# A change to a kernel

A Trainium2 kernel in raw Bass. Each change is traced through the code before it is run; then its result is given, and at the end why.

## The inputs

From the reference program:

~~~python
D_MODEL = 1024
BATCH = 1
SEQ = 256
DEPTH = 1
N_HEADS_A = 8
HEAD_DIM = 64
WIDTH_A = N_HEADS_A * HEAD_DIM
IDX_HEADS = 8
IDX_DIM = 64
TOPK_MAX = 256
N_HEADS_B = 8
WIDTH_B = N_HEADS_B * HEAD_DIM
N_BUCKETS = 32
MAX_DISTANCE = 128
PEER_HEADS = 8
N_KEYS = 128
N_EXPERTS = N_KEYS * N_KEYS
PEER_QDIM = 256
PEER_HALF = PEER_QDIM // 2
PEER_TOPK = 16
Q_BLOCK = 128
TOK_CHUNK = 128
EPS = 1e-6
IN_SPLIT_SIZES = (WIDTH_A, WIDTH_A, WIDTH_A,
                  IDX_HEADS * IDX_DIM, IDX_DIM, IDX_HEADS,
                  WIDTH_B, WIDTH_B, WIDTH_B,
                  D_MODEL, D_MODEL)
IN_WIDTH = 3 * WIDTH_A + IDX_HEADS * IDX_DIM + IDX_DIM + IDX_HEADS + 3 * WIDTH_B + 2 * D_MODEL
MEM_LEN = 256
CONV_CH = D_MODEL // 4
MOBA_WIDTH = D_MODEL // 2
N_MOBA_HEADS = MOBA_WIDTH // HEAD_DIM
GLA_WIDTH = D_MODEL // 4
N_GLA_HEADS = 4
GLA_DV = GLA_WIDTH // N_GLA_HEADS
GLA_DK = GLA_DV // 2
GLA_KEY_WIDTH = N_GLA_HEADS * GLA_DK
GLA_GATE_RANK = 16
GLA_CHUNK = 64
def setup_inputs(seed=0):
    out = dict(first_inputs(seed))
    for name, value in second_inputs(seed + 1).items():
        if name != "x":
            out[name + "_2"] = value
    return out
def setup_inputs(seed=0):
    import zlib
    import numpy as np
    out = dict(_drawn_inputs(seed))
    spreads = {}
    factors = {'b_ada': 3.869,
     'norm1_g': 3.13,
     'norm2_g': 2.907,
     'sc_conv_b_2': 6.102,
     'gla_b_gate_2': 8.0,
     'gla_norm_g_2': 4.015,
     'norm_xattn_g_2': 8.0,
     'norm_mem_g_2': 7.302,
     'ffn_conv_b_2': 23.552,
     'norm_ffn_g_2': 8.0}
    for name, (base, spread) in spreads.items():
        noise = np.random.default_rng([zlib.crc32(name.encode()), seed]).standard_normal(out[name].shape)
        drawn = base * np.exp(spread * noise) if base else spread * noise
        out[name] = __import__('jax').numpy.asarray(drawn.astype(out[name].dtype))
    for name, factor in factors.items():
        out[name] = (out[name] * factor).astype(out[name].dtype)
    return out
~~~

## The kernel

This version passes the check below. Parts that the changes do not touch are left out, as marked.

~~~python
import math
from contextlib import ExitStack
import numpy as np
import concourse.bass as bass
from concourse import mybir
from concourse.alu_op_type import AluOpType as ALU
ACT = mybir.ActivationFunctionType
F32 = mybir.dt.float32
U32 = mybir.dt.uint32
F32R = mybir.dt.float32r
F16 = mybir.dt.float16
AX = mybir.AxisListType.X
T = 256
# ... lines 14 to 26 left out
    def wait_ge(self, sem, v):
        if self.met.get(id(sem), 0) < v:
            self.e.wait_ge(sem, v)
            self.met[id(sem)] = v
class Tally:
    def __init__(self, sem):
        self.sem = sem
# ... lines 34 to 41 left out
    def start(self, steps):
        self.left.append(steps)
# ... lines 44 to 52 left out
def tri3(ap, n):
    return ap.rearrange("p (a b) -> p a b", a=n)
class Plan:
    def __init__(self):
        self.units = []
        self.part = {}
        self.at = {}
    def add(self, name, n, where, kind="split"):
        for _ in range(n):
# ... lines 62 to 67 left out
        turn, last, uses = {}, {}, {}
        self.slot, self.use, self.slot_prev = [0] * n, [0] * n, [None] * n
        for i, (_, _, where, _) in enumerate(self.units):
# ... lines 71 to 75 left out
    def buffers(self, ring_of, lead_of, late, free):
# ... lines 77 to 79 left out
        last, at, hi, raw = {}, {}, 0, 0
        order, newest, before = {}, None, ()
        for i, (_, _, _, kind) in enumerate(self.units):
# ... lines 83 to 113 left out
        for i, (_, _, _, k) in enumerate(self.units):
# ... lines 115 to 161 left out
def stream_plan():
    P = Plan()
# ... lines 164 to 167 left out
        for _ in range(k):
# ... lines 169 to 182 left out
    PQ0, U0, PA0, UP0, QI0 = P.at["w_pq", 0], P.at["u", 0], P.at["w_pa", 0], P.at["w_up", 0], P.at["w_qi", 0]
# ... lines 184 to 188 left out
    def lead_of(i):
        return 0 if i < QI0 - 1 else 4 if QA0 - 2 <= i < PA0 else 3 if i < PQ0 - 1 else 2 if i < XK0 - 2 else 3 if i < XL0 else 4 if i < XL0 + 2 else 5 if i < UP0 else 6
    P.buffers(ring_of, lead_of, {QI0 + 2: QI0 + 1}, (7,))
    first = [P.at[nm, j] for nm in ("w_pq", "w2_xq") for j in range(2)] + list(range(UP0, UP0 + 4))
    O0, DN6 = P.at["w2_o", 0], P.at["w_dn", 6]
    busy = [P.at["v", 92], P.at["v", 95], UP0 + 4]
# ... lines 195 to 201 stand in the diff
        return (PQ0 <= i < U0 + TB0 and i % 2 == 0) or (i >= U0 + TB0 + 64 and i % 3 == 0)
    P.lows(on_pool)
    P.products(
        [("lin", "w_qi", 4, 8), ("one", "w_ki"), ("lin", "w_qb", 4, 8), ("lin", "w_kb", 4, 8), ("nat", "w_vb", 512),
         ("lin", "w_qa", 4, 8), ("lin", "w_ka", 4, 8), ("nat", "w_va", 512), ("lin", "w_g", 16, 8), ("lin", "w_pb", 8, 4),
         ("lin", "w_pa", 8, 4), ("lin", "w_o", 8, 8), ("lin", "w_pq", 16, 8), ("lin", "u", 128, 8)]
        + [("one", "v")] * 128 + [("one", "w2_xk")]
        + [("lin", "w2_mq", 4, 8), ("lin", "w2_mk", 4, 8), ("one", "w2_lr"), ("nat", "w2_mv", 512), ("lin", "w2_gk", 2, 8),
# ... lines 210 to 227 left out
def attention_banks():
    out = {}
    for it in range(4):
# ... lines 231 to 237 stand in the diff
ROW = (2, 3, 4, 0)
ADDS = (0, 5, 5, 2, 5, 5, 5)
SUMS = (8, 3, 3, 1, 3, 3, 3)
def square_row(q, k):
    return ROW[k % 4] if q in (0, 3) or k == 0 else (3, 4, 0)[(k - 1) % 3]
def adds_before(q):
    return sum(ADDS[:q])
def sums_before(q):
    return sum(SUMS[:q])
# ... lines 247 to 252 stand in the diff
    return 2 * ((TB0 + g) // 2)
def rows_on_act(g):
# ... lines 255 to 267 left out
def build(nc, A, out, scratch, x_kept):
    with ExitStack() as ctx:
        V, S, G, TE, SP = nc.vector, nc.scalar, nc.gpsimd, nc.tensor, nc.sync
        P = stream_plan()
        U = P.units
        EV = evac_counts()
        bank_of, att_bank = block_banks(), attention_banks()
        def sb(name, shape, dt=F32, where=ctx):
            return where.enter_context(nc.sbuf_tensor(name, shape, dt))
        def sem(name):
            return ctx.enter_context(nc.semaphore(name))
# ... lines 279 to 282 left out
        H_all = sb("H", [128, 16 + 16 * T], F32R)
        H = H_all[:, 0:16 * T].rearrange("p (z k t) -> p z k t", z=2, k=8)
# ... lines 285 to 288 left out
        rT = sb("rT", [128, 5, T])
        banks = [ctx.enter_context(nc.psum_tensor(f"bank{i}", [128, 512], F32)) for i in range(8)]
# ... lines 291 to 318 left out
        def pieces(t, *sizes):
            at, got = 0, []
# ... lines 321 to 325 left out
        ident, ones, tri_gt = cst[:, 0:128], cst[:, 128:256], cst[:, 256:384]
# ... lines 327 to 363 left out
        xkT, xv, bmm, mqT, mkT, mv, ccT, uT, ctmp, gqk, goT, gv, lrT, sc_b, gt = pieces(
# ... lines 365 to 382 left out
        slot_in = [sem(f"slot_in{i}") for i in range(13)]
        vecs_in, cst_in, x_in, oh_in, rb_in, sk_in, mem_in, bmm_in, wg_in, bg_in, gc_in = (
            sem(n) for n in ("vecs_in", "cst_in", "x_in", "oh_in", "rb_in", "sk_in", "mem_in", "bmm_in", "wg_in", "bg_in", "gc_in"))
        skew_out, skew_in, y_out = sem("skew_out"), sem("skew_in"), sem("y_out")
        hi_done, lo_v, lo_g, pe_done, ev_a, ev_v = (sem(n) for n in ("hi_done", "lo_v", "lo_g", "pe_done", "ev_a", "ev_v"))
        cond_done, ada_done, ada_sum, mod_done, mod_prep = (sem(n) for n in ("cond_done", "ada_done", "ada_sum", "mod_done", "mod_prep"))
        sq_done, sq_add, sq_sum, rt_done, nw_done, r_done, n_t, n_hi, n_lo, n_keep = (
# ... lines 390 to 395 stand in the diff
        wi_t, wi_v, x_qk, x_rel, x_c, x_ws, x_af, x_md, x_ma, x_bm = (
            sem(n) for n in ("wi_t", "wi_v", "x_qk", "x_rel", "x_c", "x_ws", "x_af", "x_md", "x_ma", "x_bm"))
        k_qk, k_abs, k_e1, k_ln, k_min, k_lb, k_lm, k_m1, k_cum, k_suf, k_e2, k_m2, k_av, k_yh, k_yl = (
            sem(n) for n in ("k_qk", "k_abs", "k_e1", "k_ln", "k_min", "k_lb", "k_lm", "k_m1", "k_cum", "k_suf", "k_e2", "k_m2", "k_av", "k_yh", "k_yl"))
        a_qk, a_l, a_mx, a_ng, a_e, a_rc, a_sc, a_tr, a_pt, a_av, a_yh, a_yl = (
            sem(n) for n in ("a_qk", "a_l", "a_mx", "a_ng", "a_e", "a_rc", "a_sc", "a_tr", "a_pt", "a_av", "a_yh", "a_yl"))
        mg_sum, mg_hi, mg_lo, pk_mm, pk_s = (sem(n) for n in ("mg_sum", "mg_hi", "mg_lo", "pk_mm", "pk_s"))
        rt_c, rt_d, rt_e, rt_f, rt_p, rt_m = (sem(n) for n in ("rt_c", "rt_d", "rt_e", "rt_f", "rt_p", "rt_m"))
        x_sp, x_re = sem("x_sp"), sem("x_re")
        t_neg, t_p, t_e, t_r, t_g, t_abs, t_y, t_mm, t_out, t_cp = (
            sem(n) for n in ("t_neg", "t_p", "t_e", "t_r", "t_g", "t_abs", "t_y", "t_mm", "t_out", "t_cp"))
        c_hi, c_lo, fn_a, fn_v, fn_t, h_past = (sem(n) for n in ("c_hi", "c_lo", "fn_a", "fn_v", "fn_t", "h_past"))
        g_p, g_a, g_v, g_g = sem("g_p"), sem("g_a"), sem("g_v"), sem("g_g")
        cv_z, cv_c, cv_hi, cv_lo = sem("cv_z"), sem("cv_c"), sem("cv_hi"), sem("cv_lo")
        f_g = sem("f_g")
        f_id, f_t1, f_t2, f_e, f_x, f_hi, f_lo = (sem(n) for n in ("f_id", "f_t1", "f_t2", "f_e", "f_x", "f_hi", "f_lo"))
# ... lines 412 to 418 left out
        def evac(name, p):
            eng, n = EV[name, p]
            return (ev_a if eng == "A" else ev_v, n)
        eps = sm[:, 124:125]
        eps2, g4, gfm = sm[:, 126:127], sm[:, 128:136], sm[:, 136:144]
        def mean(q):
# ... lines 425 to 430 stand in the diff
            return gfm[:, j:j + 1] if q == 3 else vec("norm_xattn_g" if q == 4 else "norm_ffn_g", j)
        squares_sum = rT[:, 2, :]
        sq3 = tri3(fn, 8)
        def square_at(q, k):
            return sq3[:, k - 4, :] if q == 3 and k >= 4 else rT[:, square_row(q, k), :]
        def bias_a(h, t, W):
            a = 0 if t == 0 else 128
            return bm3[:, h:h + 3:2, a:a + W]
        def bias_m(h, t, W):
            a = 0 if t == 0 else 128
            return bmm3[:, h:h + 3:2, a:a + W]
        def lanes(t, n):
            return [t[:, z * 512:(z + 1) * 512] for z in range(n)]
        ATT_A = dict(heads=8, i0=0, l0=0, q=qa3, k=ka3, v=va3, bias=bias_a, nk=lambda t: t + 1, L=lanes(sc_a, 4), PT=lanes(sc_a[:, 2048:3072], 2), Y=Ya, y0=0)
        ATT_M = dict(heads=8, i0=8, l0=8, q=tri3(mqT, 4), k=tri3(mkT, 4), v=tri3(mv, 2), bias=bias_m, nk=lambda t: t + 1, L=lanes(sc_b, 4), PT=lanes(sc_b[:, 2048:3072], 2), Y=Ym, y0=2)
# ... lines 446 to 451 stand in the diff
        def tensor_program(t):
            jobs = Jobs()
            freed = [None] * 8
            st = {"pos": 0, "ada": 0, "sum": 0}
            def mm(o, l, r, start, stop):
                return TE.matmul(o, l, r, start=start, stop=stop, skip_group_check=True)
# ... lines 458 to 461 left out
            def claim(b):
                if freed[b]:
                    t.wait_ge(*freed[b])
                return banks[b]
# ... lines 466 to 494 left out
            def lin(name, ncols, rhs, need, kt=8, conc=3, after_block=None, after_unit=None, both=False, order=range(8), alone=0, begin=0):
# ... lines 496 to 542 left out
            def lin_nat(name, lhs, need, width):
                b2 = [bank_of[name, 0], bank_of[name, 1]]
                kk = UNIT // width
                for c in range(8 // kk):
                    wh, wl = unit(name)
                    for b in b2:
                        claim(b)
                    for ki in range(kk):
                        k = c * kk + ki
                        need(k)
                        w = slice(ki * width, (ki + 1) * width)
                        for tt in range(2):
                            last = mm3(banks[b2[tt]][:, 0:width], lhs(k, tt), (wh[:, w], wl[:, w]), k == 0, k == 7)
                    last.then_inc(pe_done, 1)
                for tt in range(2):
                    freed[b2[tt]] = evac(name, tt)
            def one(name, rhs, need, p=0):
                wh, wl = unit(name)
                b = bank_of[name, p]
                claim(b)
                for k in range(8):
                    need(k)
                    last = mm3(banks[b][:, 0:T], (wh[:, k * 128:(k + 1) * 128], wl[:, k * 128:(k + 1) * 128]), rhs(k), k == 0, k == 7)
                last.then_inc(pe_done, 1)
                freed[b] = evac(name, p)
            def of(X):
                return lambda k: (X[:, 0, k, :], X[:, 1, k, :])
            def of_t(X):
# ... lines 571 to 577 stand in the diff
                claim(7)
                t.wait_ge(cst_in, 16)
                t.wait_ge(sq_add, adds_before(q) + 5)
                sum_up(q, squares_sum, True, False)
                for k in (6, 7):
                    t.wait_ge(sq_done, 8 * q + k + 1)
                    sum_up(q, rT[:, square_row(q, k), :], False, k == 7)
                freed[7] = (r_done, q + 1) if q in (4, 6) else (n_t, 8 * scaled_before(q) + 8)
            def attend(att, need, need_v=None):
                y_banks = (2, 3)
                its = items(att)
                i0, l0, vN = att["i0"], att["l0"], att["v"]
                def scores(p):
# ... lines 591 to 594 left out
                    for i in range(2):
                        for it in two:
                            pair, tt, par = its[it]
                            W = 128 * att["nk"](tt)
                            rows = slice(64 * par, 64 * par + 64)
                            b, h = att_bank[i0 + it, "s"], 4 * pair + par + 2 * i
                            last = mm(banks[b][:, i * 256:i * 256 + W], att["q"][rows, h // 2, tt * 128:(tt + 1) * 128],
                                      att["k"][rows, h // 2, 0:W], True, True)
                            if i == 1:
                                last.then_inc(a_qk, 1)
                                freed[b] = (a_l, l0 + it + 1) if att["bias"] else (a_e, 2 * (i0 + it + 1))
                def turned(it):
                    pair, tt, par = its[it]
# ... lines 608 to 618 stand in the diff
                    two = (2 * p, 2 * p + 1)
                    nk = att["nk"](its[2 * p][1])
                    if p % 2 == 0:
                        for b in y_banks:
                            claim(b)
                    if need_v:
                        need_v()
                    t.wait_ge(a_pt, i0 + 2 * p + 2)
                    for i in range(2):
                        for k in range(nk):
                            for it in two:
                                pair, tt, par = its[it]
                                _, PT, _ = lane(att, it)
# ... lines 632 to 686 left out
            mh = normed(0)
            lin("w_qi", 4, hk, mh, both=True)
            one("w_ki", hk, mh)
            def index_steps():
# ... lines 691 to 698 left out
                for tt in range(2):
                    W = 128 * (tt + 1)
# ... lines 701 to 917 left out
            for k in (6, 7):
                first_units(k)
# ... lines 920 to 937 stand in the diff
                t.wait_ge(bg_in, 16)
                for tt in range(2):
# ... lines 940 to 945 left out
                o = claim(7)
                t.wait_ge(gc_in, 16)
                t.wait_ge(g_v, GV["la"])
# ... lines 949 to 957 stand in the diff
                        t.wait_ge(g_p, h + 1)
# ... lines 959 to 964 left out
                t.wait_ge(g_a, GA["at"] + 1)
# ... lines 966 to 970 left out
                t.wait_ge(*evac("w2_gv", 1))
# ... lines 972 to 991 left out
                t.wait_ge(g_a, GA["sq"])
# ... lines 993 to 999 stand in the diff
            lin("w2_ch", 2, hk, mh)
            lin("w2_cb", 2, hk, mh)
            lin("w2_go", 2, hk, mh)
# ... lines 1003 to 1013 left out
            for j in range(2):
                one("w2_xq", hk, lambda k: t.wait_ge(un_lo, 8 + k + 1), j)
            def need_x():
                t.wait_ge(*evac("w2_xq", 1))
                t.wait_ge(*evac("w2_xl", 0))
            values = memory_values()
            fill(values, 1)
            work = attend(ATT_X, need_x, lambda: t.wait_ge(*evac("w2_xv", 0)))
# ... lines 1022 to 1029 left out
            lin("w2_xo", 8, of(Ym), lambda k: t.wait_ge(a_yl, 8 + k + 1), kt=2)
# ... lines 1031 to 1049 left out
            lin("w_dn", 8, of(act_t), lambda k: t.wait_ge(f_lo, k + 1), kt=22)
            total(6)
            assert st["pos"] == len(U)
        def scalar_program(s):
            jobs = Jobs()
            st = {"pos": 0}
            def splits():
                for m in P.hi_at[st["pos"]]:
# ... lines 1058 to 1064 left out
                    S.copy(buf(m)[0], slots[P.slot[m]]).then_inc(hi_done, 1)
# ... lines 1066 to 1072 left out
            def units(name, n, conc=3):
                for _ in range(n):
                    unit(name, conc)
# ... lines 1076 to 1078 left out
            def copy_out(name, p, dst, width=512, rows=128):
                S.copy(dst, take_out(name, p)[0:rows, 0:width]).then_inc(ev_a, 1)
# ... lines 1081 to 1084 left out
            def nat_copy(name, dst, width):
                units(name, 8 * width // UNIT)
                for tt in range(2):
                    copy_out(name, tt, dst[:, tt * width:(tt + 1) * width], width)
            def root_table():
                S.activation(sm[:, 125:126], eps, ACT.Abs_reciprocal_sqrt)
            def square(q, k, src):
                if k == 0 and q:
# ... lines 1093 to 1099 stand in the diff
                    elif q == 3:
                        s.wait_ge(fn_t, 4)
# ... lines 1102 to 1104 left out
            def high(q, j):
                both, n = unscaled(q)
                s.wait_ge(c_half, 4)
                S.activation(both[:, 0, j, :], xT[:, j, :], ACT.Identity, scale=gain_of(q, j)).then_inc(un_hi, 1)
# ... lines 1109 to 1118 left out
            def root(q):
                if q == 3:
# ... lines 1121 to 1125 left out
                    S.activation(rT[:, 1, :], mean(q), ACT.Abs_reciprocal_sqrt).then_inc(rt_done, 1)
# ... lines 1127 to 1131 left out
                S.activation(rT[:, 1, :], mean(q), ACT.Abs_reciprocal_sqrt, bias=eps).then_inc(rt_done, 1)
            def hi_of(i):
                return MH[:, 0, :, :] if i == 2 else H[:, 0, :, :]
            def norm_steps(i, shift=None):
                for j in range(8):
                    tmp, hi = rT[:, ROW[j % 4], :] if i else xs3[:, j, :], hi_of(i)[:, j, :]
                    s.wait_ge(n_t, 8 * scaled_before(i) + j + 1)
                    if shift:
                        S.activation(hi, tmp, ACT.Identity, bias=shift(j)).then_inc(n_hi, 1)
                    else:
                        S.copy(hi, tmp).then_inc(n_hi, 1)
# ... lines 1143 to 1146 left out
            def attend(att, first_need):
                its = items(att)
                i0 = att["i0"]
                def exps(it):
                    pair, tt, par = its[it]
                    W = 128 * att["nk"](tt)
                    L, _, stt = lane(att, it)
                    if att["bias"]:
                        s.wait_ge(a_mx, i0 + it + 1)
                        src, scale = L[:, :, 0:W], 1.0
                    else:
                        s.wait_ge(a_ng, it + 1)
                        src, scale = tri3(banks[att_bank[i0 + it, "s"]][:, :], 2)[:, :, 0:W], 0.125
                    for i in range(2):
                        S.activation(L[:, i, 0:W], src[:, i, :], ACT.Exp, bias=stt[:, i:i + 1], scale=scale,
                                     accum_out=stt[:, 4 + i:5 + i]).then_inc(a_e, 1)
                def turned(it):
# ... lines 1164 to 1175 stand in the diff
                        for i in range(2):
                            j = att["y0"] + 2 * (it // 4) + i
                            S.copy(att["Y"][:, 0, j, :], banks[2 + i][:, 0:T]).then_inc(a_yh, 1)
                n = len(its)
                for k in range(n + 4):
                    if att["bias"]:
                        if k % 2 and 0 <= k - 3 < n:
                            turned(k - 3)
                            turned(k - 2)
                    elif 0 <= k - 2 < n:
                        turned(k - 2)
                    if k < n:
                        exps(k)
                    if 0 <= k - 3 < n:
                        heads_out(k - 3)
                    yield
# ... lines 1192 to 1201 left out
            def bias_tables(heads):
                for h in heads:
                    s.wait_ge(b_mm, h + 1)
                    S.copy(sg[:, 384 * h:384 * h + 384], banks[bias_bank[h]][:, 0:384]).then_inc(b_cp, 1)
# ... lines 1206 to 1217 left out
            S.copy(wk, o[:, 0:T]).then_inc(ev_a, 1)
            for par in range(2):
                S.copy(kiT[64 * par:64 * par + 64, :], o[0:64, 0:T]).then_inc(ev_a, 1)
            def index_steps():
                yield
                q = 0
                for tt in range(2):
                    W = 128 * (tt + 1)
# ... lines 1226 to 1228 left out
                    for g in range(2):
                        for par in range(2):
                            h = par + 4 * g
                            s.wait_ge(x_qk, q + 1)
                            S.activation(rel[:, h:h + 3:2, :], tri3(banks[index_bank[q % 4]][:, :], 2)[:, :, 0:W], ACT.Relu).then_inc(x_rel, 1)
# ... lines 1234 to 1351 left out
            def coef(i):
                s.wait_ge(t_out, 64)
                s.wait_ge(t_cp, 64)
                if ("gated", i // 2) in EV:
                    s.wait_ge(*evac("gated", i // 2))
                if i >= 8:
                    s.wait_ge(pe_done, P.unit_no[P.at["v", i - 8]])
                S.copy(cf[i % 8][0], P3[:, i, :]).then_inc(c_hi, 1)
            for i in range(4):
                if i < 3:
                    s.wait_ge(h_past, i + 1)
                else:
                    s.wait_ge(pe_done, P.unit_no[P.at["u", 127]])
# ... lines 1365 to 1388 left out
            for i in (1, 3):
                S.copy(fn[:, i * 512:(i + 1) * 512], banks[i][:, :]).then_inc(fn_a, 1)
# ... lines 1391 to 1406 left out
            unit("w2_mq")
            s.wait_ge(r_done, 4)
            S.activation(rT[:, 1, :], banks[7][:, 0:T], ACT.Abs_reciprocal_sqrt, bias=eps).then_inc(rt_done, 1)
            S.dma_start(bmm3, A["bmm"]).then_inc(bmm_in, 16)
            S.dma_start(gt[0:16, 1280:1408], A["w_gate"]).then_inc(wg_in, 16)
            S.dma_start(gt[0:1, 1408:1536], A["b_gate"]).then_inc(bg_in, 16)
            S.dma_start(gt[:, 1536:1792], A["gcst"]).then_inc(gc_in, 16)
# ... lines 1414 to 1427 stand in the diff
                S.activation(la, la, ACT.Exp, scale=-1.0).then_inc(g_a, 1)
                s.wait_ge(g_a, 2)
# ... lines 1430 to 1433 left out
                S.copy(bT, banks[7][:, 0:256]).then_inc(g_a, 1)
# ... lines 1435 to 1437 left out
                for c in range(4):
# ... lines 1439 to 1447 stand in the diff
                yield
                s.wait_ge(g_p, 7)
                S.copy(keN, banks[6][:, 0:256]).then_inc(g_a, 1)
# ... lines 1451 to 1453 left out
                for pr in range(2):
                    s.wait_ge(g_p, 11 + pr)
                    S.copy(oT[:, pr, :], banks[6 + pr][:, 0:256]).then_inc(g_a, 1)
# ... lines 1457 to 1461 left out
                yield
                yield
# ... lines 1464 to 1469 stand in the diff
            units("w2_ch", 2)
            units("w2_cb", 2)
            s.wait_ge(*evac("w2_cb", 0))
            S.copy(flat(Ym[:, 0, 0:2, :]), ctmp).then_inc(cv_hi, 1)
# ... lines 1474 to 1505 left out
            def ffn_steps(c):
# ... lines 1507 to 1513 left out
                S.copy(act_t[:, 0, c, :], e).then_inc(f_hi, 1)
# ... lines 1515 to 1534 left out
        def vector_program(v):
# ... lines 1536 to 1591 left out
            def units(name, n, conc=3):
                for _ in range(n):
                    unit(name, conc)
# ... lines 1595 to 1598 left out
            def newton(y, ms, out, last, e=EPS):
                nw.up(V.scalar_tensor_tensor(out=out, in0=ms, scalar=e, in1=y, op0=ALU.add, op1=ALU.mult))
                v.wait_ge(nw.sem, nw.n)
                nw.up(V.tensor_tensor(out, out, y, ALU.mult))
                v.wait_ge(nw.sem, nw.n)
                V.scalar_tensor_tensor(out=out, in0=out, scalar=3.0, in1=y, op0=ALU.subtract, op1=ALU.mult).then_inc(last, 1)
            def root(q):
                v.wait_ge(rt_done, q + 1 if q < 4 else q + 2)
                newton(rT[:, 1, :], mean(q), recip(q), r_done, 0.0 if q == 3 else EPS)
                v.wait_ge(r_done, q + 1)
            def norm_steps(i, src, gain, shift=None):
# ... lines 1610 to 1622 stand in the diff
                    pass
            def low(q, tiles):
                both, n = unscaled(q)
                for j in tiles:
                    v.wait_ge(un_hi, n + j + 1)
                    V.scalar_tensor_tensor(out=both[:, 1, j, :], in0=xT[:, j, :], scalar=gain_of(q, j), in1=both[:, 0, j, :].bitcast(F32),
                                           op0=ALU.mult, op1=ALU.subtract).then_inc(un_lo, 1)
# ... lines 1630 to 1641 left out
            def attend(att, first_need):
                its = items(att)
                i0, l0 = att["i0"], att["l0"]
                def soft(it):
                    pair, tt, par = its[it]
                    W = 128 * att["nk"](tt)
                    L, _, stt = lane(att, it)
                    L = L[:, :, 0:W]
                    o = tri3(banks[att_bank[i0 + it, "s"]][:, :], 2)[:, :, 0:W]
                    v.wait_ge(a_qk, i0 + it + 1)
                    if it >= 4:
                        v.wait_ge(a_tr, i0 + it - 3)
                        v.wait_ge(a_e, 2 * (i0 + it - 3))
                    else:
                        first_need()
                    if att["bias"]:
# ... lines 1658 to 1660 left out
                        V.tensor_reduce(stt[:, 0:2], L, AX, ALU.max, negate=True).then_inc(a_mx, 1)
                    else:
                        V.tensor_reduce(stt[:, 2:4], o, AX, ALU.max).then_inc(a_mx, 1)
                        v.wait_ge(a_mx, i0 + it + 1)
                        V.tensor_scalar(stt[:, 0:2], stt[:, 2:4], -0.125, None, ALU.mult).then_inc(a_ng, 1)
                def weigh(it):
                    pair, tt, par = its[it]
                    W = 128 * att["nk"](tt)
                    L, _, stt = lane(att, it)
                    v.wait_ge(a_e, 2 * (i0 + it + 1))
                    V.reciprocal(stt[:, 6:8], stt[:, 4:6]).then_inc(a_rc, 1)
                    v.wait_ge(a_rc, i0 + it + 1)
                    for i in range(2):
                        V.tensor_scalar(L[:, i, 0:W], L[:, i, 0:W], stt[:, 6 + i:7 + i], None, ALU.mult).then_inc(a_sc, 1)
                def heads_out(it):
                    if it % 4 == 3:
                        for i in range(2):
# ... lines 1678 to 1680 left out
                            V.tensor_tensor(att["Y"][:, 1, j, :], banks[2 + i][:, 0:T], att["Y"][:, 0, j, :].bitcast(F32), ALU.subtract).then_inc(a_yl, 1)
# ... lines 1682 to 1735 left out
            def index_steps():
# ... lines 1737 to 1739 left out
                for tt in range(2):
                    W = 128 * (tt + 1)
# ... lines 1742 to 2015 left out
            def coef(i):
                hi, lo = cf[i % 8]
                v.wait_ge(c_hi, i + 1)
                V.tensor_tensor(lo, P3[:, i, :], hi.bitcast(F32), ALU.subtract).then_inc(c_lo, 1)
# ... lines 2020 to 2031 left out
            v.wait_ge(pe_done, P.unit_no[P.at["v", 127]])
# ... lines 2033 to 2055 left out
                V.tensor_tensor(tri3(mqT[:, p * 512:(p + 1) * 512], 2), tri3(take_out("w2_mq", p), 2),
                                s2.rearrange("p (a t) -> p a t", a=1).broadcast_to((128, 2, T)), ALU.mult).then_inc(ev_v, 1)
# ... lines 2058 to 2062 left out
            def keep_steps():
                yield
                v.wait_ge(rt_done, 5)
                newton(rT[:, 1, :], banks[7][:, 0:T], banks[7][:, T:2 * T], kp_done)
# ... lines 2067 to 2070 left out
                keep(range(4, 8), lambda j: vec("final_g", j))
            jobs.start(keep_steps())
# ... lines 2073 to 2080 stand in the diff
                gq, gk = gqk[:, 0:256], gqk[:, 256:512]
                oF, sqg = gt[:, 2048:2560], gt[:, 0:512]
# ... lines 2083 to 2088 stand in the diff
                v.wait_ge(g_v, 1)
                v.wait_ge(g_a, 3)
# ... lines 2091 to 2099 stand in the diff
                V.tensor_tensor(en, gk, en, ALU.mult).then_inc(g_v, 1)
                V.tensor_tensor(kend, gk, kend, ALU.mult).then_inc(g_v, 1)
# ... lines 2102 to 2126 left out
                V.scalar_tensor_tensor(out=rr, in0=t_, scalar=3.0, in1=sqg, op0=ALU.subtract, op1=ALU.mult).then_inc(g_v, 1)
# ... lines 2128 to 2131 left out
                v.wait_ge(*evac("w2_go", 0))
                V.tensor_tensor(oF, oF, goT, ALU.mult).then_inc(g_v, 1)
                yield
# ... lines 2135 to 2140 stand in the diff
            units("w2_ch", 2)
            o = take_out("w2_ch", 0)
            v.wait_ge(*evac("w2_cc", 0))
            V.tensor_tensor(uv[:, :, 2:258], tri3(o[:, :], 2), tri3(ccT, 2), ALU.mult).then_inc(ev_v, 1)
            cc = Tally(cv_c)
            def conv_steps():
                v.wait_ge(*evac("w2_ch", 0))
                v.wait_ge(cv_z, 1)
                for j in range(2):
                    c_ = ctmp[:, j * 256:(j + 1) * 256]
                    cc.up(V.tensor_scalar(c_, uv[:, j, 2:258], vec("sc_w", 4 + j), vec("sc_b", j), ALU.mult, ALU.add))
                    for tap in (1, 0):
                        v.wait_ge(cc.sem, cc.n)
# ... lines 2154 to 2158 left out
            v.wait_ge(cc.sem, cc.n)
# ... lines 2160 to 2162 left out
            V.tensor_tensor(flat(Ym[:, 1, 0:2, :]), ctmp, flat(Ym[:, 0, 0:2, :]).bitcast(F32), ALU.subtract).then_inc(cv_lo, 1)
# ... lines 2164 to 2197 left out
            V.tensor_copy(rT[:, 1, :], recip(5)).then_inc(r_kept, 1)
            for _ in scaled:
                pass
            def ffn_steps(c):
# ... lines 2202 to 2225 left out
                V.tensor_tensor(act_t[:, 1, c, :], e, act_t[:, 0, c, :].bitcast(F32), ALU.subtract).then_inc(f_lo, 1)
            for c in range(22):
                units("w_up", 2 if c < 21 else 1, 6)
                if c == 0:
                    o = tri3(take_out("w_up", 0), 2)
                    v.wait_ge(r_kept, 2)
                    V.tensor_tensor(o, o, rT[:, 1, :].rearrange("p (a t) -> p a t", a=1).broadcast_to((128, 2, T)), ALU.mult).then_inc(f_r, 1)
# ... lines 2233 to 2242 left out
        def gpsimd_program(g):
            jobs = Jobs()
            st = {"pos": 0}
            def units(n):
                for _ in range(n):
                    for m in P.lo_at[st["pos"]]:
                        if P.lo_pool[m]:
                            hi, lo = buf(m)
                            g.wait_ge(hi_done, P.hi_no[m])
                            G.tensor_tensor(lo, slots[P.slot[m]], hi.bitcast(F32), ALU.subtract).then_inc(lo_g, 1)
                    st["pos"] += 1
                    jobs.step()
            def all_units(name):
                units(P.part[name])
            def add_steps(q):
                acc = squares_sum
                for k in range(1, ADDS[q] + 1):
# ... lines 2260 to 2262 left out
                    G.tensor_tensor(acc, acc if k > 1 else rT[:, square_row(q, 0), :], rT[:, square_row(q, k), :], ALU.add).then_inc(sq_add, 1)
                    yield
            def adds(q):
# ... lines 2266 to 2272 stand in the diff
                    g.wait_ge(n_hi, 8 * scaled_before(i) + j + 1)
                    G.tensor_tensor(lo, tmp, hi, ALU.subtract).then_inc(n_lo, 1)
# ... lines 2275 to 2293 left out
            for tt in range(2):
                W = 128 * (tt + 1)
# ... lines 2296 to 2305 left out
            def masked(heads):
                for h in heads:
                    G.tensor_tensor(bm3[:, h, 0:128], bm3[:, h, 256:384], madd[:, 0:128], ALU.add).then_inc(x_bm, 1)
                    g.wait_ge(x_bm, 2 * h + 1)
                    G.tensor_tensor(bm3[:, h, 128:384], bm3[:, h, 128:384], madd[:, 128:384], ALU.add).then_inc(x_bm, 1)
            masked(range(2))
            g.wait_ge(cst_in, 16)
            for w in range(2):
# ... lines 2314 to 2329 stand in the diff
            jobs.start(add_steps(2))
            units(8)
# ... lines 2332 to 2337 left out
            for i in range(2):
                g.wait_ge(sq_done, 8 * 3 + 2 * i + 2)
                G.tensor_tensor(sq3[:, 4 + i, :], rT[:, square_row(3, 2 * i), :], rT[:, square_row(3, 2 * i + 1), :], ALU.add).then_inc(sq_add, 1)
# ... lines 2341 to 2344 left out
            def gla_steps():
# ... lines 2346 to 2348 left out
                for h in range(4):
                    g.wait_ge(g_a, GA["at"] + h % 2 + 1)
# ... lines 2351 to 2443 left out
def lay_out(i):
# ... lines 2445 to 2457 left out
    A["w_o"] = tiles(f["w_out"][0], 8, 2)
    A["w_pq"] = tiles(f["peer_wq"][0], 8, 2)
# ... lines 2460 to 2467 left out
    A["w2_mq"], A["w2_mk"], A["w2_mv"] = tiles(p2[3], 8, 2), tiles(p2[4], 8, 2), rows(p2[5], 512)
    A["w2_gk"] = tiles(np.concatenate([p2[6], p2[7]], 1), 8, 2)
    A["w2_gv"], A["w2_go"] = rows(p2[8], 256), tiles(p2[9], 8, 2)
    A["w2_lr"] = tiles(pad(p2[10], 128), 8, 1)
# ... lines 2472 to 2476 left out
    def ag(a):
        x, y = a[:, :2752], a[:, 2752:]
        both = np.concatenate([x[:, :2688].reshape(-1, 21, 1, 128), y[:, :2688].reshape(-1, 21, 1, 128)], 2).reshape(-1, 5376)
# ... lines 2480 to 2520 left out
~~~

## The check

Each version is built for the chip and then run in the instruction-level simulator with its race detector on. The run must end, and the outputs must be finite and agree with the reference within bounds. A version can fail by a data race, a semaphore race, a deadlock, NaN or inf, wrong values, a read of memory that it has not written, or a refusal by the build. The simulator fills memory that was never written with NaN and refuses most reads of bytes that still belong to an earlier tile. The race detector takes semaphore waits and drains, with what follows from them, as order. Queue order serves between TensorE's matmuls and transposes, except in the row-tile case below; on another engine it does not order a compute instruction's write after an earlier compute instruction's read, whatever the distance. It also counts as data races, when nothing orders them, two engines on one PSUM bank and 32-partition quadrant, reads included; two matmuls from different row tiles of one tiling mode into one bank and quadrant; and two Pool instructions in which different Q7 cores both read or both write the same 16 partitions, the cores being counted from each operand's start partition. A wait on an engine's compute instruction covers its earlier compute instructions. Most reads of SBUF or PSUM bytes last written under another tensor's name are refused, padding included.

## Change 1, to the kernel above

~~~diff
--- before.py
+++ after.py
@@ -195,7 +195,7 @@
     def on_pool(i):
         if i in first or i in busy or O0 <= i < UP0 or i >= DN6:
             return False
-        if QI0 <= i < QI0 + 2:
+        if QI0 <= i < QI0 + 2 or PA0 + 2 <= i < PA0 + 6:
             return True
         if XK0 - 1 <= i < XK0 + 7:
             return False
@@ -231,7 +231,7 @@
         out[16 + it, "s"], out[16 + it, "t"] = 4 + it, it % 2
     for it in range(16):
         out[it, "s"] = 4 + it % 2
-        out[it, "t"] = 6 + it if it < 2 else 4 + it % 2
+        out[it, "t"] = 7 if it < 2 else 4 + it % 2
     return out
 GA = dict(bT=4, dec=11, at=11, ke=14, o=14, sq=17, rt=18, hi=19)
 GV = dict(min=1, la=3, qk=6, S=7, ms=13, lo=17)
@@ -247,6 +247,11 @@
 def scaled_before(q):
     return q - (q > 4)
 TB0 = 56
+def shared(i):
+    return i in (3, 5)
+def lows_before(q):
+    n = scaled_before(q)
+    return 8 * min(n, 3) + 4 * max(n - 3, 0)
 def gated_before(c):
     return 4 * min(max(2 * c + 2 - TB0, 0), 64)
 def taken_before(g):
@@ -390,6 +395,7 @@
             sem(n) for n in ("sq_done", "sq_add", "sq_sum", "rt_done", "nw_done", "r_done", "n_t", "n_hi", "n_lo", "n_keep"))
         sq_pair = sem("sq_pair")
         c_half, c_eps = sem("c_half"), sem("c_eps")
+        n_lv = sem("n_lv")
         un_hi, un_lo, r_kept, f_r = sem("un_hi"), sem("un_lo"), sem("r_kept"), sem("f_r")
         gf_done, s2_sum, s2_cp, z_done, kp_done = (sem(n) for n in ("gf_done", "s2_sum", "s2_cp", "z_done", "kp_done"))
         b_rep, b_mm, b_cp = sem("b_rep"), sem("b_mm"), sem("b_cp")
@@ -425,6 +431,10 @@
             return banks[2][:, 0:T] if q == 3 else banks[7][:, 0:T]
         def recip(q):
             return banks[2][:, T:2 * T] if q == 3 else rT[:, 0, :] if q == 4 else banks[7][:, T:2 * T]
+        def low_of(i, k):
+            if shared(i):
+                return (n_lo, lows_before(i) + k // 2 + 1) if k % 2 else (n_lv, 4 * (i == 5) + k // 2 + 1)
+            return n_lo, lows_before(i) + k + 1
         def unscaled(q):
             return (Ym, H, MH)[q - 3], 8 * (q - 3)
         def gain_of(q, j):
@@ -446,6 +456,8 @@
         ATT_X = dict(heads=4, i0=16, l0=16, q=tri3(xqT, 2), k=tri3(xkT, 2), v=tri3(xv, 2), bias=None, nk=lambda t: 2, L=lanes(sc_b, 4), PT=lanes(bmm, 4), Y=Ym, y0=0)
         def items(att):
             return [(pair, t, par) for pair in range(att["heads"] // 4) for t in range(2) for par in range(2)]
+        def turned_at(att, it):
+            return 128 if att["i0"] + it == 1 else 0
         def lane(att, it):
             z = it % 4
             return tri3(att["L"][z], 2), tri3(att["PT"][it % len(att["PT"])], 2), sm[:, 80 + 8 * z:88 + 8 * z]
@@ -571,7 +583,7 @@
                 return lambda k, tt: (X[:, 0, k, tt * 128:(tt + 1) * 128], X[:, 1, k, tt * 128:(tt + 1) * 128])
             hk, hkt = of(H), of_t(H)
             def normed(i):
-                return lambda k: t.wait_ge(n_lo, 8 * scaled_before(i) + k + 1)
+                return lambda k: t.wait_ge(*low_of(i, k))
             def sum_up(q, src, first, last):
                 mm(banks[7][:, 0:T], ones, src, first, last).then_inc(sq_sum, 1)
             def total(q):
@@ -608,11 +620,13 @@
                     nk = att["nk"](tt)
                     L, _, _ = lane(att, it)
                     b = att_bank[i0 + it, "t"]
-                    claim(b)
+                    o = turned_at(att, it)
+                    if not o:
+                        claim(b)
                     t.wait_ge(a_sc, 2 * (i0 + it + 1))
                     for i in range(2):
                         for k in range(nk):
-                            last = TE.transpose(banks[b][:, i * 256 + k * 128:i * 256 + k * 128 + 128], L[:, i, k * 128:(k + 1) * 128], ident)
+                            last = TE.transpose(banks[b][:, i * 256 + o + k * 128:i * 256 + o + k * 128 + 128], L[:, i, k * 128:(k + 1) * 128], ident)
                     last.then_inc(a_tr, 1)
                     freed[b] = (a_pt, i0 + it + 1)
                 def values(p):
@@ -920,18 +934,12 @@
             freed[b] = evac("w2_mq", 0)
             lin("w2_mq", 4, of(Ym), lambda k: t.wait_ge(un_lo, k + 1), begin=1)
             mh = normed(3)
-            lin("w2_mk", 4, hk, mh, both=True, alone=4)
-            one("w2_lr", hk, mh)
-            lin_nat("w2_mv", hkt, mh, 512)
-            def need_m():
-                t.wait_ge(*evac("w2_mq", 1))
-                t.wait_ge(*evac("w2_mk", 1))
-            jobs.start(attend(ATT_M, need_m, lambda: t.wait_ge(*evac("w2_mv", 1))))
             def gla_steps():
                 eb, en, kend, keN = gt[:, 512:768], gt[:, 768:1024], gt[:, 1024:1280], gt[:, 1792:2048]
                 tri64, la = gt[:, 1536:1664], gt[:, 0:256]
                 AT = sc_g[:, 0:1024].rearrange("p (h t c) -> p h t c", h=4, t=2)
                 St = bmm[:, 2048:2816].rearrange("p (c e) -> p c e", c=3)
+                yield
                 o = claim(6)
                 t.wait_ge(*evac("w2_lr", 0))
                 t.wait_ge(wg_in, 16)
@@ -949,9 +957,8 @@
                 for tt in range(2):
                     last = mm(o[:, tt * 128:(tt + 1) * 128], la[:, tt * 128:(tt + 1) * 128], tri64, True, True)
                 last.then_inc(g_p, 1)
-                yield
-                yield
-                yield
+                for _ in range(6):
+                    yield
                 t.wait_ge(g_v, GV["qk"])
                 for h in range(4):
                     if h >= 2:
@@ -993,7 +1000,14 @@
                 mm(banks[6][:, :], bd64, gt[:, 0:512], True, True).then_inc(g_p, 1)
                 freed[6] = (g_v, GV["ms"])
                 freed[7] = (g_a, GA["o"] + 2)
+            lin("w2_mk", 4, hk, mh, both=True, alone=4)
+            one("w2_lr", hk, mh)
             jobs.start(gla_steps())
+            lin_nat("w2_mv", hkt, mh, 512)
+            def need_m():
+                t.wait_ge(*evac("w2_mq", 1))
+                t.wait_ge(*evac("w2_mk", 1))
+            jobs.start(attend(ATT_M, need_m, lambda: t.wait_ge(*evac("w2_mv", 1))))
             lin("w2_gk", 2, hk, mh)
             lin_nat("w2_gv", hkt, mh, 256)
             lin("w2_cc", 2, hk, mh)
@@ -1093,7 +1107,9 @@
                     if q != 5:
                         root_table()
                     s.wait_ge(sq_sum, sums_before(q))
-                    s.wait_ge(n_lo, 8 * scaled_before(q))
+                    s.wait_ge(n_lo, lows_before(q))
+                    if q > 3:
+                        s.wait_ge(n_lv, 8 if q == 6 else 4)
                 if k >= 4:
                     if q == 0:
                         s.wait_ge(sq_sum, sums_before(q) + k - 3)
@@ -1164,12 +1180,13 @@
                     pair, tt, par = its[it]
                     W = 128 * att["nk"](tt)
                     _, PT, _ = lane(att, it)
-                    s.wait_ge(a_tr, i0 + it + 1)
+                    s.wait_ge(a_tr, i0 + it + (2 if i0 + it == 0 else 1))
                     if it >= len(att["PT"]):
                         s.wait_ge(a_av, i0 + it - len(att["PT"]) + 1)
                     else:
                         first_need()
-                    S.copy(PT[:, :, 0:W], tri3(banks[att_bank[i0 + it, "t"]][:, :], 2)[:, :, 0:W]).then_inc(a_pt, 1)
+                    o = turned_at(att, it)
+                    S.copy(PT[:, :, 0:W], tri3(banks[att_bank[i0 + it, "t"]][:, :], 2)[:, :, o:o + W]).then_inc(a_pt, 1)
                 def heads_out(it):
                     if it % 4 == 3:
                         s.wait_ge(a_av, i0 + it + 1)
@@ -1414,14 +1431,13 @@
             lin_copy("w2_mk", 4, mkT)
             unit("w2_lr")
             copy_out("w2_lr", 0, lrT[0:16, :], T, 16)
-            nat_copy("w2_mv", mv, 512)
-            jobs.start(attend(ATT_M, lambda: None))
             def gla_steps():
                 la, bT = gt[:, 0:256], gt[:, 256:512]
                 eb, en, kend, keN = gt[:, 512:768], gt[:, 768:1024], gt[:, 1024:1280], gt[:, 1792:2048]
                 oF = gt[:, 2048:2560]
                 oT = tri3(oF, 2)
                 dec = sm[:, 120:124]
+                yield
                 s.wait_ge(g_p, 1)
                 S.activation(la, banks[6][:, 0:256], ACT.Abs).then_inc(g_a, 1)
                 s.wait_ge(g_a, 1)
@@ -1439,9 +1455,8 @@
                     S.activation(kend[:, c * 64:(c + 1) * 64], bT[:, c * 64:(c + 1) * 64], ACT.Exp, scale=-1.0,
                                  bias=bT[:, c * 64 + 63:c * 64 + 64]).then_inc(g_a, 1)
                 S.activation(dec, bT[:, 63:256:64], ACT.Exp).then_inc(g_a, 1)
-                yield
-                yield
-                yield
+                for _ in range(6):
+                    yield
                 for i in range(2):
                     s.wait_ge(g_p, 5 + i)
                     S.copy(tri3(sc_g[:, 0:1024], 4)[:, i:4:2, :], tri3(banks[6 + i][:, :], 2)).then_inc(g_a, 1)
@@ -1464,6 +1479,8 @@
                 s.wait_ge(g_v, GV["lo"] - 1)
                 S.copy(flat(Ym[:, 0, 6:8, :]), oF).then_inc(g_a, 1)
             jobs.start(gla_steps())
+            nat_copy("w2_mv", mv, 512)
+            jobs.start(attend(ATT_M, lambda: None))
             lin_copy("w2_gk", 2, gqk)
             nat_copy("w2_gv", gv, 256)
             lin_copy("w2_cc", 2, ccT)
@@ -1610,13 +1627,17 @@
                 for j in range(8 if shift is None else 10):
                     if j < 8:
                         if j >= 4:
-                            v.wait_ge(n_lo, 8 * scaled_before(i) + j - 3)
+                            v.wait_ge(*low_of(i, j - 4))
                         V.scalar_tensor_tensor(out=rT[:, ROW[j % 4], :], in0=src[:, j, :], scalar=gain(j), in1=recip(i),
                                                op0=ALU.mult, op1=ALU.mult).then_inc(n_t, 1)
                     if shift is not None and j >= 2:
                         v.wait_ge(n_hi, 8 * scaled_before(i) + j - 1)
                         V.scalar_tensor_tensor(out=H[:, 1, j - 2, :], in0=rT[:, ROW[(j - 2) % 4], :], scalar=shift(j - 2),
                                                in1=H[:, 0, j - 2, :].bitcast(F32), op0=ALU.add, op1=ALU.subtract).then_inc(n_lo, 1)
+                    for k in (j - 2,) if j < 7 else (j - 1,):
+                        if shared(i) and k >= 0 and k % 2 == 0:
+                            v.wait_ge(n_hi, 8 * scaled_before(i) + k + 1)
+                            V.tensor_tensor(H[:, 1, k, :], rT[:, ROW[k % 4], :], H[:, 0, k, :].bitcast(F32), ALU.subtract).then_inc(n_lv, 1)
                     yield
             def norm(*a, **k):
                 for _ in norm_steps(*a, **k):
@@ -2073,8 +2094,6 @@
             units("w2_mq", 1)
             units("w2_mk", 4)
             unit("w2_lr")
-            units("w2_mv", 4)
-            jobs.start(attend(ATT_M, lambda: v.wait_ge(bmm_in, 16)))
             def gla_steps():
                 la, bT = gt[:, 0:256], gt[:, 256:512]
                 eb, en, kend = gt[:, 512:768], gt[:, 768:1024], gt[:, 1024:1280]
@@ -2083,6 +2102,7 @@
                 St = bmm[:, 2048:2816].rearrange("p (c e) -> p c e", c=3)
                 dec = sm[:, 120:124]
                 hm2 = gt[:, 1664:1668].rearrange("p (h o) -> p h o", o=1).broadcast_to((128, 4, 64))
+                yield
                 v.wait_ge(g_p, 1)
                 v.wait_ge(g_a, 1)
                 V.tensor_scalar(bT, banks[6][:, 0:256], 0.0, None, ALU.min).then_inc(g_v, 1)
@@ -2091,9 +2111,8 @@
                 V.tensor_tensor(la, bT, la, ALU.subtract).then_inc(g_v, 1)
                 v.wait_ge(g_v, 2)
                 V.tensor_scalar(la, la, 1.0 / 16.0, None, ALU.mult).then_inc(g_v, 1)
-                yield
-                yield
-                yield
+                for _ in range(6):
+                    yield
                 v.wait_ge(g_a, GA["dec"])
                 v.wait_ge(*evac("w2_gk", 0))
                 V.scalar_tensor_tensor(out=eb, in0=gq, scalar=32 ** -0.5, in1=eb, op0=ALU.mult, op1=ALU.mult).then_inc(g_v, 1)
@@ -2135,6 +2154,8 @@
                 v.wait_ge(g_a, GA["hi"])
                 V.tensor_tensor(flat(Ym[:, 1, 6:8, :]), oF, flat(Ym[:, 0, 6:8, :]).bitcast(F32), ALU.subtract).then_inc(g_v, 1)
             jobs.start(gla_steps())
+            units("w2_mv", 4)
+            jobs.start(attend(ATT_M, lambda: v.wait_ge(bmm_in, 16)))
             units("w2_gk", 2)
             units("w2_gv", 2)
             units("w2_cc", 2)
@@ -2266,7 +2287,7 @@
                 for _ in add_steps(q):
                     pass
             def norm_steps(i):
-                for j in range(8):
+                for j in range(1, 8, 2) if shared(i) else range(8):
                     tmp = rT[:, ROW[j % 4], :]
                     both = MH if i == 2 else H
                     hi, lo = both[:, 0, j, :].bitcast(F32), both[:, 1, j, :]
@@ -2314,16 +2335,15 @@
                 for i in range(4):
                     g.wait_ge(k_lm, 4 * w + i + 1)
                     G.tensor_tensor(diagonals(zs[i][2]), diagonals(zs[i][2]), up2, ALU.mult).then_inc(k_m1, 1)
-                if w == 0:
-                    masked(range(2, 5))
                 for i in range(4):
                     g.wait_ge(k_e2, 4 * w + i + 1)
                     G.tensor_tensor(diagonals(zs[i][1]), diagonals(zs[i][1]), up2, ALU.mult).then_inc(k_m2, 1)
                 if w == 0:
-                    masked(range(5, 8))
+                    masked(range(2, 8))
+            st["pos"] = P.at["w_pb", 0]
+            units(P.at["w_o", 2] - st["pos"])
             adds(1)
-            st["pos"] = P.at["w_o", 0]
-            all_units("w_o")
+            units(P.at["w_pq", 0] - st["pos"])
             all_units("w_pq")
             all_units("u")
             units(78)
~~~

### Trace

1. The diff, hunk by hunk.
 - `on_pool`: units PA0+2..PA0+5 get their low part from Pool.
 - `attention_banks`: the "t" bank of items 0 and 1 becomes 7; it was 6 and 7.
 - `shared`, `lows_before`, `n_lv`, `low_of`: new counts for low parts in norms 3 and 5.
 - `turned_at`: column offset 128 for item 1.
 - Tensor: `normed` uses `low_of`; `turned` skips `claim` for item 1; `gla_steps` is started before `w2_mv`, with an initial `yield` and six yields instead of three.
 - Scalar: `square` waits on `lows_before(q)` and `n_lv`; `turned` waits `a_tr` 2 for item 0; `gla_steps` moves likewise.
 - Vector: `norm_steps` writes even low tiles of H; `gla_steps` moves likewise.
 - Pool: odd tiles only in norms 3 and 5; `masked(range(2, 8))` is merged; units from `w_pb` to `w_o` 2 run before `adds(1)`.

2. Pool lows. In `lin_nat`, `kk = UNIT // width` with four units at width 512 gives UNIT = 1024. So w_pa (8 blocks of 4 k-tiles) has 4 units, and PA0+2..PA0+5 are w_pa 2, 3 and w_o 0, 1. The lead there is 3 (4 below PA0). If lows are listed at unit minus lead, the first stands at PA0-2 or PA0-1, inside w_pb. The last stands no later than PA0+5. Pool walks from `P.at["w_pb", 0]` up to `w_o` 2, then `adds(1)`, then the rest to `w_pq`. No position in w_pb..w_o is skipped or visited twice. The body of `lo_at` is left out.

3. Can Pool now block itself? Those lows wait `hi_done` for w_pa and w_o units, which belong before the output projection. `adds(1)` waits for squares of a norm after w_o, so the order follows the data. The merged `masked(range(2, 8))` comes after the w = 0 `k_m2` products. `masked(range(5, 8))` stood there already; only heads 2..4 are later. A cycle would need Vector to wait on `x_bm` for those heads ahead of work that leads to `k_e2` at w = 0. Attention A starts after w_va, whereas the k chain follows w_vb, 12 units earlier. The exact placement is left out; no printed line makes the cycle.

4. Bank 7 for items 0 and 1. Both have tt = 0, so W = 128. Item 0 writes columns 0..127 and 256..383; item 1, with o = 128, writes 128..255 and 384..511. All fit in the 512 columns and are disjoint. Item 0 claims the bank; item 1 writes after it in TensorE order, with no engine meant to read in between.
 Does Scalar read bank 7 during item 1's transposes? Its wait for item 0 is `a_tr` ≥ i0+it+2 = 2, so both transposes are complete. The Trainium skill's PSUM page makes same-bank, same-quadrant access by two engines an error, and this wait removes it. A transpose that clears written-bits is harmless, since nothing accumulates there.

5. Does the later `a_pt` 1 deadlock? Scalar runs `turned(0)` and `turned(1)` together at k = 3 and already needed `a_tr` 2 in that step. `exps(0)` and `exps(1)` precede at k = 0 and 1, so `a_sc` for item 1 can come. `values(0)` waits `a_pt` 2. The last `freed[7]` is (`a_pt`, 2), covering both copies. For i0 = 8 and 16, `turned_at` is 0 and the special wait does not apply. Item 1's read slice is `o:o + W` = 128:256 in each half, matching the write.

6. Low counts. `scaled_before` for q = 3, 4, 5, 6 is 3, 4, 4, 5, so `lows_before` is 24, 28, 28, 32. Pool makes 8 for each of the norms up to 2 that it owns (Vector makes those with a shift), then 4 for norm 3 and 4 for norm 5: 24, 28, 32. Odd tiles 1, 3, 5, 7 give `k // 2 + 1` = 1..4. Even tiles 0, 2, 4, 6 give `n_lv` 1..4 in norm 3 and 5..8 in norm 5. All match.

7. The Vector loop by hand, shift None. j = 2 makes tile 0; j = 4 tile 2; j = 6 tile 4; j = 7, through `(j - 1,)`, tile 6. j = 3 and 5 select odd k and skip.
 Row reuse: j = 4 first waits `low_of(i, 0)` = `n_lv` 1, issued at j = 2. j = 5 waits Pool's tile 1. j = 6 waits tile 2, issued at j = 4. j = 7 waits Pool's tile 3. No wait precedes its own increment. At j = 7 the wait is `n_hi` 8n+7, which needs `n_t` 8n+7, issued at j = 6.

8. Ordering of the new Vector write. It reads rT and the high part, both finished when `n_hi` for that tile is met, since Scalar waited `n_t`. The write to `H[:, 1, k, :]` comes after Scalar's write to the high half of the same tile, so earlier TensorE readers that Scalar's write follows are covered too. Operands are SBUF on full partitions, the form Pool uses, and starts share a quadrant, so the two-SBUF-input hazard is absent. Consumers wait through `normed` on `low_of`.

9. Later overwrites of rT. `square` at k = 0 waits `n_lo` 28 and `n_lv` 4 for q = 4 and 5, and 32 and 8 for q = 6. These are the totals of all preceding low readers. q = 3 needs 24 and no `n_lv`. Any other `n_lo` wait in left-out lines cannot be judged.

10. GLA timing. Old, on Vector: block A at the first gk step, block B three steps later, on the second gv unit. New, on Vector: step 1 (mv 0) stops at the initial yield; block A runs at step 2 (mv 1); six yields put block B at step 8. The steps are mv 1–4, gk 5–6, gv 7–8, so on Vector block B is again the second gv unit. The added yields agree on Tensor, Scalar and Vector.

11. Is block A ready at mv 1? TensorE waits `evac("w2_lr", 0)`, `wg_in`, `bg_in`, `gc_in`; Scalar issued those DMAs before mk, and its `copy_out("w2_lr"...)` precedes its start. Vector waits `g_p` 1 and `g_a` 1 before reading bank 6, so the two readers do not collide. Vector's `g_v` 3 needs nothing beyond `g_p` 1 and Scalar's `g_a`, so no ring closes. Block A claims banks 6 and 7 while `w2_mv` accumulates in `bank_of["w2_mv", ·]`. If that were 6 or 7, its partial sums would be lost. `block_banks` is left out; nothing printed puts mv there. Bank 7 is also used by `keep_steps`, which starts several units earlier; `claim(7)` waits whatever `freed[7]` holds.

12. Order of the two jobs in one step. GLA now precedes attention M in the job list on all three engines, so the reversal is symmetric. `St` lies in `bmm[:, 2048:2816]`, under bias heads 5 to 7, so it must be written after `soft(7)` reads them. Their unit positions are unchanged; only a coincidence in one step would matter. The `St` write is left out, so this stays open without a printed fault.

13. Weighing. The counts, the shared bank and the yield alignment all close. The riskiest new access is item 1's unclaimed write to bank 7, closed by Scalar's `a_tr` ≥ 2 wait before the first read. Residual risks are mv's banks and the place of the `St` write. The forecast is a pass.

Verdict before the run: it passes the check (chance of passing: 73 in 100).

### Result

The version passed the check. It also gave the right result on a Trainium2 chip.

## Why change 1 passed

A near version failed with a data race:

~~~text
PsumBankConflict: PSUM bank conflict (core 0): Activation READ(bank7) and the earlier PE WRITE(bank7) both use PSUM bank 7, partitions 0-31, and nothing orders them: the earlier instruction is PE instruction #1002 and engine Activation is only synchronized with PE instructions through #1000.
Prior Instruction I-2164 :  PE Matmult out=[dt.float32@bank7_set+384:[[512, 128], [1, 128]]] in=[dt.float32@cst_set:[[768, 128], [1, 128]], dt.float32@PA_set+18048:[[20624, 128], [1, 128]]] start_tensor_calc=True stop_tensor_calc=True is_transpose=True tile_size=(128, 128) tile_position=(0, 0)  update:S[a_tr]++1
[cut]
~~~

From that version to this one:

~~~diff
--- before.py
+++ after.py
@@ -1181,5 +1181,5 @@
                     W = 128 * att["nk"](tt)
                     _, PT, _ = lane(att, it)
-                    s.wait_ge(a_tr, i0 + it + 1)
+                    s.wait_ge(a_tr, i0 + it + (2 if i0 + it == 0 else 1))
                     if it >= len(att["PT"]):
                         s.wait_ge(a_av, i0 + it - len(att["PT"]) + 1)
~~~

The place most easily broken is bank 7, which `out[it, "t"] = 7 if it < 2` now gives to items 0 and 1 both. `turned_at` puts item 1 at offset 128, so its bytes are disjoint from item 0's. Different bytes do not help: the check counts two engines on one bank and quadrant, and the PSUM skill page says the same of the chip. That rule decides the case.

TensorE does not `claim` the bank for item 1, so nothing there waits for Scalar's copy of item 0. Scalar must wait for both turns, which `s.wait_ge(a_tr, i0 + it + (2 if i0 + it == 0 else 1))` does: the value is 2 for item 0.

The near version waits for 1. Its message names the pair: an Activation read of bank 7 and PE instruction #1002, a transpose to `bank7_set+384` that updates `a_tr`. That is item 1's second transpose (1·256 + 128 = 384). Activation was synchronized only through #1000, likely item 0's last transpose.

The stronger wait makes no cycle. At k = 3 Scalar runs `turned(0)` and `turned(1)`, and the latter needed `a_tr` 2 already. TensorE's `values(0)` waits `a_pt` 2, after both turns. The later claim of bank 7 sees `(a_pt, 2)`, set by item 1.

The trace in hindsight. The forecast was right. Steps 4 and 5 decided it: the shared bank, the disjoint columns, the wait for 2 and the absence of a ring. 

The recounts hold: `lows_before` 24, 28, 28, 32, and on Vector the second GLA block at step 8, the second gv unit.

Steps 2, 3, 8, 11 and 12 rested partly on left-out lines: `lo_at`, where attention A starts, earlier readers of H, the banks of `w2_mv`, and the write of `St`. The pass settles these doubts for the check, and the chip run gave the right result.

To carry over. When two transposes are packed into one PSUM bank and the second skips its claim, check that the engine that copies the first out waits for the last write to that bank, since disjoint columns do not prevent a conflict.
